# A change to a kernel

A Trainium2 kernel in raw Bass. Each change is traced through the code before it is run; then its result is given, and at the end why.

## The inputs

From the reference program:

~~~python
D_MODEL = 1024
BATCH = 1
SEQ = 256
DEPTH = 2
N_META = 16
BLOCK = 128
N_A_LAYERS = DEPTH // 2
N_B_LAYERS = DEPTH - N_A_LAYERS
CONV_WIDTH = 31
N_HEADS = 8
HEAD_DIM = D_MODEL // (2 * N_HEADS)
V_DIM = 2 * HEAD_DIM
ROT_DIM = HEAD_DIM // 4
ROPE_THETA = 500000.0
PEER_HEADS = 8
PEER_KEYS = 128
PEER_EXPERTS = PEER_KEYS * PEER_KEYS
PEER_HALF = 128
PEER_QDIM = 2 * PEER_HALF
PEER_TOPK = 16
PEER_CHUNK = 128
EPS = 1e-6
N_MIXERS = 3
HEAD_DIM_2 = 64
N_HEADS_2 = D_MODEL // HEAD_DIM_2
D_FF = 4 * D_MODEL
ROPE_THETA_2 = 10000.0
NORM_EPS = 1e-6
NEG_INF = -1e30
NSA_KV_GROUPS = 4
NSA_CMP_LEN = 32
NSA_CMP_STRIDE = 16
NSA_CMP_HIDDEN = 4 * HEAD_DIM_2
NSA_SEL_LEN = 64
NSA_TOP_N = 16
NSA_WINDOW = 512
NSA_SEL_QBLOCK = 32
NSA_FORCE_BONUS = 1000.0
FOX_QBLOCK = 128
SWA_KV_HEADS = 2
SWA_WINDOW = 128
BAND_QBLOCK = 128
N_LAYERS_A = len(range(0, DEPTH, N_MIXERS))
N_LAYERS_B = len(range(1, DEPTH, N_MIXERS))
N_LAYERS_C = len(range(2, DEPTH, N_MIXERS))
def setup_inputs(seed=0):
    out = dict(first_inputs(seed))
    for name, value in second_inputs(seed + 1).items():
        if name != "x":
            out[name + "_2"] = value
    return out
def setup_inputs(seed=0):
    import zlib
    import numpy as np
    out = dict(_drawn_inputs(seed))
    spreads = {}
    factors = {'a_norm_g': 8.0,
     'a_pw1_b': 3.706,
     'a_ln_g': 5.103,
     'a_ln_b': 3.687,
     'kv_norm_g': 6.938,
     'b_norm_g': 8.0,
     'b_lambda_k2': 3.258,
     'b_subln_g': 7.771,
     'f_norm_g': 8.0,
     'f_wq': 3.143,
     'f_subkey1': 3.248,
     'f_subkey2': 3.227,
     'f_u': 3.524,
     'f_v': 3.118,
     'final_norm_g': 5.728}
    for name, (base, spread) in spreads.items():
        noise = np.random.default_rng([zlib.crc32(name.encode()), seed]).standard_normal(out[name].shape)
        drawn = base * np.exp(spread * noise) if base else spread * noise
        out[name] = jnp.asarray(drawn.astype(out[name].dtype))
    for name, factor in factors.items():
        out[name] = (out[name] * factor).astype(out[name].dtype)
    return out
~~~

## The kernel

This version passes the check below. Parts that the changes do not touch are left out, as marked.

~~~python
from contextlib import ExitStack
import numpy as np
import concourse.bass as bass
from concourse import mybir
F32 = mybir.dt.float32
F32R = mybir.dt.float32r
U32 = mybir.dt.uint32
I32 = mybir.dt.int32
ALU = mybir.AluOpType
ACT = mybir.ActivationFunctionType
AX_X = mybir.AxisListType.X
P = 128
D = 1024
NC = D // P
META = 16
SEQ = 256
T0 = META + SEQ
NT = SEQ // P
CONV_W = 31
EPS = 1e-6
HEADS = 8
TOPK = 16
KEYS = 128
LAM_INIT = float(0.8 - 0.6 * np.exp(-0.3 * 1))
NEG = -1e30
# ... lines 26 to 31 left out
NCMP = (SEQ - CMP_L) // CMP_STEP + 1
GROUPS = 4
SCALE = 0.125
# ... lines 35 to 38 left out
NCAND = sum(na * nb for _, na, nb in CAND_ROWS)
# ... lines 40 to 56 left out
STAGES = [
# ... lines 58 to 65 left out
    ("dense", dict(chunks=2 * KEYS - EARLY[0], what="peer", tokens=SEQ, n=KEYS, early=EARLY[0], layer=0, meta=True,
                   finals=NC, joined=True)),
# ... lines 68 to 77 stand in the diff
    ("peer_select", dict(layer=1, tokens=SEQ)),
    ("dense", dict(chunks=2 * KEYS - EARLY[1], what="peer", tokens=SEQ, n=KEYS, early=EARLY[1], layer=1, finals=NC,
                   joined=True)),
# ... lines 81 to 94 left out
    ("norm", dict(gain="norm_g_2", gi=6, tokens=SEQ, squares=NC, of="halves", joined=True)),
    ("dense", dict(chunks=2 * FFC, what="mlp", tokens=SEQ, n=FFC, early=0, layer=0, gi=7, squares=NC, joined=True)),
    ("norm_add", dict(finals=NC // 2, joined=True)),
# ... lines 98 to 109 stand in the diff
        bars += not q.get("joined")
        squares_n += q.get("squares", 0)
# ... lines 112 to 118 left out
        rope_chunks += {"kv_proj": 8, "q_proj": 8, "nsa_proj": 14}.get(kind, 0)
        if kind == "dense":
# ... lines 121 to 129 stand in the diff
            picks += NT
        out.append(s)
# ... lines 132 to 135 left out
def build_program(nc, dram, spill, meta_dram, out):
    stages = lay_out_stages()
    with ExitStack() as ctx:
        def sb(name, shape, dt=F32):
            return ctx.enter_context(nc.sbuf_tensor(name, shape, dt))
        def sem(name):
            return ctx.enter_context(nc.semaphore(name))
        h = sb("h", [P, NC, T0])
        x_hi = sb("x_hi", [P, NC, T0], F32R)
        x_lo = sb("x_lo", [P, NC, T0], F32R)
# ... lines 146 to 159 left out
        small = sb("small", [P, 96])
# ... lines 161 to 167 left out
        banks = ctx.enter_context(nc.psum_tensor("banks", [P, 8, 512], F32))
        cols = {}
        at = 0
# ... lines 171 to 173 left out
        ident, mean_w, iota = cols["ident"], cols["mean_w"], cols["iota"]
# ... lines 175 to 208 left out
        pv.at = max(pv.at, pq.at)
# ... lines 210 to 213 left out
        first = dict(tk, hit=hit0, code=pv(HEADS, NCAND), posf=pv(HEADS, TOPK), ex=pv(HEADS, TOPK))
# ... lines 215 to 217 left out
        pv.at = P * KEYS
        second = dict(tk, hit=pv(HEADS * TOPK, NCAND), code=pv(HEADS, NCAND), posf=pv(HEADS, TOPK), ex=pv(HEADS, TOPK))
# ... lines 220 to 235 left out
        av = Carve()
# ... lines 237 to 244 stand in the diff
        o_sq = av(NT, D)
        mo = o_sq.rearrange("p t n -> p (t n)").rearrange("p (c t) -> p c t", c=NC)
# ... lines 247 to 255 stand in the diff
            set_b[name] = arena[:, at:at + n]
# ... lines 257 to 261 left out
        at = cc_at
# ... lines 263 to 272 left out
        cc.at = (cc.at + 7) // 8 * 8
# ... lines 274 to 282 left out
        cc.at = max(cc.at, fz_end)
        rope_out = Carve(cc.at)(3, SEQ)
        pair_p = cc(3, 2 * SEQ)
        cc.at = (cc.at + 7) // 8 * 8
# ... lines 287 to 290 left out
        cc.at = max(cc.at, blocks_at + 2 * 2 * 2 * SEQ)
# ... lines 292 to 299 left out
        v_at = 4 * NC * SEQ
        fox_v_hi, fox_v_lo = rounded("fox_v_hi", v_at, 2, 8, 2, P), rounded("fox_v_lo", cmp_at, 2, 8, 2, P)
        nsa_v_hi, nsa_v_lo = rounded("nsa_v_hi", v_at, 2, 2, 2, 2, P), rounded("nsa_v_lo", v_at + 16 * P, 2, 2, 2, 2, P)
        mask_r = rounded("mask_r", v_at + 32 * P, 2 * SEQ)
        ident_r = rounded("ident_r", v_at + 32 * P + 2 * SEQ, P)
        assert v_at + 32 * P + 2 * SEQ + P <= 13024
        pair_pT = rounded("pair_pT", blocks_at, 2, 2, 2 * SEQ)
        kc_hi, kc_lo = rounded("kc_hi", cmp_at, 2, 32), rounded("kc_lo", cmp_at + 64, 2, 32)
        vc_hi, vc_lo = rounded("vc_hi", cmp_at + 128, 2, 4, P), rounded("vc_lo", cmp_at + 128 + NC * P, 2, 4, P)
        cmp_pT_hi = rounded("cmp_pT_hi", cmp_at + 128 + 2 * NC * P, 2, SEQ)
        cmp_pT_lo = rounded("cmp_pT_lo", cmp_at + 128 + 2 * NC * P + 2 * SEQ, 2, SEQ)
        decay = nc.alloc_sbuf_tensor_at("decay", [16, 2, 2 * SEQ], F32R, offset=arena_from + 4 * decay_at)
        pair_row_max, pair_neg_max, pair_row_sum, pair_coef_ = (att_small[:, i] for i in range(4))
# ... lines 313 to 325 stand in the diff
        x_scaled, x_hi_ready, x_lo_ready = sem("x_scaled"), sem("x_hi_ready"), sem("x_lo_ready")
# ... lines 327 to 360 left out
        raw_ready, rot_ready, cos_ready, rope_done = (sem(n) for n in ("raw_ready", "rot_ready", "cos_ready", "rope_done"))
# ... lines 362 to 367 left out
        act_ready, gated_ready = sem("act_ready"), sem("gated_ready")
# ... lines 369 to 375 stand in the diff
        pair_scored, pair_max, pair_exp, pair_coef = (sem(n) for n in ("pair_scored", "pair_max", "pair_exp", "pair_coef"))
        pair_scaled, pair_scaled_pool, pair_turned = (sem(n) for n in ("pair_scaled", "pair_scaled_pool", "pair_turned"))
        pair_hi, pair_lo, pair_weighed, out_hi, out_lo = (sem(n) for n in (
# ... lines 379 to 422 left out
            def mark(self, ins):
                ins.then_inc(self.sem, 1)
                self.n += 1
                return self.n
            def join(self, n=None):
                self.eng.wait_ge(self.sem, self.n if n is None else n)
            def link(self, ins):
                self.mark(ins)
                self.join()
# ... lines 432 to 497 left out
        def block_rows(eng, kv):
            src = (kcT, vcT)[kv]
            dst = blocks[kv].rearrange("p l (g c) -> p l g c", g=GROUPS)
            for g in range(GROUPS):
                rows = slice(64 * (g % 2), 64 * (g % 2) + 64)
                tokens = src[rows, g // 2].rearrange("p (c l f) -> p l f c", l=8, f=2)
                for par in range(2):
                    for half in range(2):
                        ins = eng.tensor_tensor(
                            dst[64 * par:64 * par + 64, 8 * half:8 * half + 8, g],
# ... lines 508 to 539 stand in the diff
                sp.dma_start(h[:, 2 * j:2 * j + 2, :], dram["x"][:, 2 * j:2 * j + 2]).then_inc(x_landed[j], 16)
# ... lines 541 to 597 left out
                def store(k, i=None):
                    sp.wait_ge(early_act_ready, plus(e0 + k + 1, i, 4))
                    sp.dma_start(spill[bass.ds(plus(k, i, 4), 1), :, 0:s["tokens"]].rearrange("a p n -> (a p) n"),
                                 early_act[:, k % 4, 0:s["tokens"]]).then_inc(spill_stored[k % 4], 16)
# ... lines 602 to 633 left out
        def _(pe):
# ... lines 635 to 638 left out
            def project(n, bank, tokens, i=None, x_run=None, parts=None):
                tk_ = tok_slice(tokens)
                for half in range(2):
                    pe.wait_ge(lo_ready, plus(2 * n + half + 1, i, 16))
                    for c in range(4):
                        cc_ = 4 * half + c
                        if x_run is not None:
                            pe.wait_ge(x_lo_ready, NC * x_run + cc_ + 1)
                        if parts is not None:
                            pe.wait_ge(parts[0], parts[1] + cc_ + 1)
                        mm = three(banks[:, bank, 0:tokens], lambda w: w[:, half_of(n, half), c * P:(c + 1) * P],
                                   x_hi[:, cc_, tk_], x_lo[:, cc_, tk_], cc_ == 0, cc_ == NC - 1)
                    mm.then_inc(half_used, 1)
# ... lines 652 to 680 left out
            def norm_twice(s):
# ... lines 682 to 688 left out
                spread_rstd(s["su0"] + 2, SEQ, rstd2_col, SEQ).then_inc(rstd_spread, 2)
# ... lines 690 to 699 left out
            def proj(s, tokens):
# ... lines 701 to 707 stand in the diff
# ... lines 708 to 714 left out
                tiles = peer_token_tiles(s["tokens"])
# ... lines 716 to 743 left out
                def turn(i):
                    pe.wait_ge(tile_picks, s["pt0"] + (len(tiles) if i else 1))
                    if i:
                        pe.wait_ge(picks_stored, s["pk0"] + i)
                    elif len(tiles) > NT:
                        pe.wait_ge(meta_x_ready, 1)
                    for j, src in enumerate((pk["k1"], pk["k2"], pk["gate"].rearrange("p a b -> p (a b)"))):
                        mm = pe.transpose(banks[:, 4, j * P:(j + 1) * P], src, ident)
                    mm.then_inc(picks_turned, 1)
# ... lines 753 to 892 left out
            def attend_pairs(s, units):
# ... lines 894 to 925 left out
                def turn(u):
                    pe.wait_ge(pair_scaled, p0 + u + 1)
                    pe.wait_ge(pair_scaled_pool, p0 + u + 1)
                    if u >= 2:
                        pe.wait_ge(pair_lo, p0 + u - 1)
                    for n, at in enumerate((SEQ + P, 0, SEQ)):
                        mm = pe.transpose(banks[:, 2 + u % 2, n * P:(n + 1) * P], pair_p[:, u % 3, at:at + P], ident)
                    mm.then_inc(pair_turned, 1)
                def weigh(u):
                    un = units[u]
                    pe.wait_ge(pair_lo, p0 + u + 1)
                    if un["first"] and un["chunk"] >= 2:
                        pe.wait_ge(out_lo, o0 + un["chunk"] - 1)
                    o = banks[:, 4 + un["chunk"] % 2, 0:SEQ]
                    first = un["first"]
                    if not fox and un["last"]:
                        if u == 3:
                            pe.wait_ge(cmp_pT_ready, 1)
                        pair, r = un["chunk"] // 4, un["chunk"] % 4
                        for v, p in ((vc_hi, cmp_pT_hi), (vc_hi, cmp_pT_lo), (vc_lo, cmp_pT_hi)):
                            pe.matmul(o, v[:, pair, r], p[:, pair], start=False, stop=False, skip_group_check=True)
                    for kt, (vh, vl) in enumerate(un["v"]):
                        at = SEQ if kt == 0 else 0
                        ph, pl = (pair_pT[:, u % 2, i, at:at + SEQ] for i in range(2))
                        for n, (v, p) in enumerate(((vh, ph), (vh, pl), (vl, ph))):
                            mm = pe.matmul(o, v, p, start=first, stop=un["last"] and kt == 1 and n == 2, skip_group_check=True)
                            first = False
                    mm.then_inc(pair_weighed, 1)
# ... lines 954 to 957 left out
                for u in range(len(units) + 3):
# ... lines 959 to 962 left out
                    if 2 <= u < len(units) + 2:
# ... lines 964 to 1012 stand in the diff
                        pe.wait_ge(bank_free, s["bf0"] + m - 3)
                    project(s["n0"] + m, m % 4, SEQ, x_run=s["x0"] - 1 if m == 0 else None)
# ... lines 1015 to 1020 left out
            for s in stages:
# ... lines 1022 to 1033 left out
                    proj_keep(s)
# ... lines 1035 to 1047 stand in the diff
            steps = Steps(act, act_step)
            def square(dst, src, n=1):
                act.activation(dst, src, ACT.Square).then_inc(squares_ready, n)
            def load_root_table():
                act.activation(small[:, 2:3], eps, ACT.Sqrt)
# ... lines 1053 to 1058 left out
            def norm_twice_roots(s):
                act.wait_ge(sum_ready, s["su0"] + 2)
# ... lines 1061 to 1152 left out
                tiles, e0 = peer_token_tiles(s["tokens"]), s["e0"]
# ... lines 1154 to 1161 left out
                    act.wait_ge(tile_scores, s["pt0"] + i + 1)
# ... lines 1163 to 1174 left out
                def store(g):
                    act.wait_ge(spread_summed, s["gg0"] + g + 1)
                    act.activation(arena[:, 256 * g:256 * (g + 1)], banks[:, g % 4, 0:256], ACT.Copy).then_inc(spread_stored, 1)
                def exps(i):
                    act.wait_ge(tops_ready, s["pt0"] + i + 1)
                    ex = tile_tk[i]["ex"]
                    act.activation(ex, ex, ACT.Exp).then_inc(exps_ready, 1)
# ... lines 1182 to 1338 left out
            def attend_pairs(s, units):
# ... lines 1340 to 1347 left out
                def exps(u):
                    act.wait_ge(pair_max, p0 + u + 1)
                    if u >= 3:
                        act.wait_ge(pair_turned, p0 + u - 2)
                    for t, n in enumerate((P, SEQ)):
                        ins = act.activation(pair_p[:, u % 3, t * SEQ:t * SEQ + n], banks[:, u % 2, t * SEQ:t * SEQ + n], ACT.Exp,
                                             bias=pair_neg_max[:, u % 3, t:t + 1], scale=SCALE,
                                             accum_out=pair_row_sum[:, u % 3, t:t + 1])
                    ins.then_inc(pair_exp, 1)
                def round_turned(u):
# ... lines 1358 to 1360 left out
                    act.activation(pair_pT[:, u % 2, 0, P:2 * SEQ], banks[:, 2 + u % 2, 0:3 * P], ACT.Copy).then_inc(pair_hi, 1)
                def round_out(u):
                    c = units[u]["chunk"]
                    act.wait_ge(pair_weighed, p0 + u + 1)
                    act.activation(x_hi[:, c, META:T0], banks[:, 4 + c % 2, 0:SEQ], ACT.Copy).then_inc(out_hi, 1)
                for u in range(len(units) + 4):
# ... lines 1367 to 1372 left out
                    if 2 <= u < len(units) + 2:
# ... lines 1374 to 1414 stand in the diff
                    act.wait_ge(half_used, 2 * (s["n0"] + m + 1))
                    dst = q_hi[:, m] if m < 8 else k_hi[:, m - 8]
                    act.activation(dst, banks[:, m % 4, 0:SEQ], ACT.Copy).then_inc(qk_hi, 1)
# ... lines 1418 to 1420 left out
                act.activation(fz[0:16, 2], fz[0:16, 1], ACT.Ln, bias=1.0).then_inc(forget_abs, 1)
                for m in range(16, 24):
                    follow(split_hi, act, s["n0"] + m)
                    if m == 18:
                        act.wait_ge(decay_split, 1)
                        act.activation(decay[:, 0].rearrange("p (a t) -> p a t", a=2),
                                       fz[0:16, 4].unsqueeze(1).broadcast_to([16, 2, SEQ]), ACT.Copy).then_inc(decay_hi, 1)
# ... lines 1428 to 1437 left out
            for s in stages:
# ... lines 1439 to 1449 left out
                elif kind == "q_proj":
# ... lines 1451 to 1463 stand in the diff
            steps = Steps(dve, dve_step)
# ... lines 1465 to 1527 left out
            def proj_add(s):
                tk_ = tok_slice(s["tokens"])
                for m in range(8):
# ... lines 1531 to 1533 left out
                    if s["bias"]:
                        ins = dve.scalar_tensor_tensor(out=dst, in0=src, scalar=vec("a_pw2_b", 0, m), in1=dst,
# ... lines 1536 to 1556 left out
                tiles = peer_token_tiles(s["tokens"])
                def tops(i):
                    t0, n = tiles[i]
                    k, nh, tk = s["pt0"] + i, tile_heads(t0), tile_tk[i]
# ... lines 1561 to 1563 left out
                    top16(P, lambda m: tile_scores_sb[i][:, m], tk["vals"], tk["idx"], tk["rest"], 2 * nh)\
# ... lines 1565 to 1579 left out
                        dve.wait_ge(tile_scores, s["pt0"] + len(tiles))
# ... lines 1581 to 1586 left out
                    k, nh, tk = s["pt0"] + i, tile_heads(t0), tile_tk[i]
# ... lines 1588 to 1737 left out
            def kv_proj(s):
# ... lines 1739 to 1741 left out
                dve.wait_ge(x_lo_ready, NC * b["x0"])
# ... lines 1743 to 1749 left out
            def q_proj(s):
                for j in range(2):
                    steps.link(dve.tensor_tensor(lam_tmp[:, j], lam_vecs[:, 2 * j], lam_vecs[:, 2 * j + 1], ALU.mult))
                dve.reduce_sum(lam_sum, lam_tmp, AX_X).then_inc(lam_sums, 1)
                rope(s, 8, SEQ, lambda m: qT[:, m], set_b["rope_sin"][:, META:T0])
# ... lines 1755 to 1760 stand in the diff
# ... lines 1761 to 1775 left out
            def nsa_compress(s):
# ... lines 1777 to 1800 left out
            def attend_pairs(s, units):
# ... lines 1802 to 1828 left out
                def maxima(u):
                    dve.wait_ge(pair_scored, p0 + u + 1)
                    steps.link(dve.reduce_max(pair_row_max[:, u % 3], banks[:, u % 2, :].rearrange("p (t k) -> p t k", t=2), AX_X))
                    dve.tensor_scalar(pair_neg_max[:, u % 3], pair_row_max[:, u % 3], -SCALE, None, ALU.mult).then_inc(pair_max, 1)
# ... lines 1833 to 1855 left out
                for u in range(len(units) + 4):
# ... lines 1857 to 1864 left out
                    if 2 <= u < len(units) + 2:
# ... lines 1866 to 1917 stand in the diff
                    hi, lo = (q_hi[:, m], q_lo[:, m]) if m < 8 else (k_hi[:, m - 8], k_lo[:, m - 8])
                    dve.wait_ge(qk_hi, m + 1)
                    dve.tensor_tensor(lo, banks[:, m % 4, 0:SEQ], hi.bitcast(F32), ALU.subtract).then_inc(bank_free, 1)
# ... lines 1921 to 1926 left out
                dve.tensor_scalar(fz[0:16, 4], fz[0:16, 2], -1.0 / SCALE, None, ALU.mult).then_inc(decay_split, 1)
# ... lines 1928 to 1950 left out
            for s in stages:
# ... lines 1952 to 1956 left out
# ... lines 1957 to 1963 stand in the diff
                    for m in range(s["chunks"]):
# ... lines 1965 to 1968 left out
# ... lines 1969 to 1975 stand in the diff
            steps = Steps(pool, pool_step)
            def remainder(s):
                tk_ = tok_slice(s.get("tokens", T0))
                for c in range(NC):
                    pool.wait_ge(x_hi_ready, NC * s["x0"] + c + 1)
                    pool.tensor_tensor(x_lo[:, c, tk_], squares[:, c, tk_], x_hi[:, c, tk_].bitcast(F32), ALU.subtract)\
                        .then_inc(x_lo_ready, 1)
            def presum(s):
                tk_ = tok_slice(s.get("tokens", SEQ))
                for c in range(1, NC - 2):
                    pool.wait_ge(squares_ready, s["sq0"] + c + 1)
                    ins = pool.tensor_tensor(squares[:, 0, tk_], squares[:, 0, tk_], squares[:, c, tk_], ALU.add)
# ... lines 1988 to 1990 left out
            def norm_add(s):
# ... lines 1992 to 2022 left out
            def peer_topk(s):
                tiles = peer_token_tiles(s["tokens"])
                def codes(i):
# ... lines 2026 to 2032 left out
                    for a, na, nb in CAND_ROWS:
                        o = tk["code"][:, :, at:at + na * nb].rearrange("p h (a b) -> p h a b", b=nb)
                        ins = pool.tensor_tensor(o, f[:, :, 0, a:a + na].unsqueeze(3).broadcast_to([P, nh, na, nb]),
# ... lines 2036 to 2038 left out
                def hits(i):
                    k, tk = s["pt0"] + i, tile_tk[i]
# ... lines 2041 to 2043 left out
                    for hd in range(HEADS):
                        code = tk["code"][:, hd].unsqueeze(1).broadcast_to([P, TOPK, NCAND])
                        ins = pool.tensor_tensor(hit4[:, hd], hit4[:, hd], code, ALU.mult)
# ... lines 2047 to 2143 left out
def rope_constants(rotated, half, theta, n_tokens, first=0):
# ... lines 2145 to 2158 left out
    ident = np.eye(P, dtype=np.float32)
    iota = np.broadcast_to(np.arange(P, dtype=np.float32), (P, P))
    tri = np.where(q[None, :] <= q[:, None], 0.0, NEG).astype(np.float32)
# ... lines 2162 to 2172 left out
    return tuple(np.ascontiguousarray(x, dtype=np.float32) for x in (a, b, cc))
def kernel(**inputs):
# ... lines 2175 to 2184 left out
    arrays = {}
# ... lines 2186 to 2191 left out
    arrays["const_c"] = np.concatenate([
        arrays["const_c"], nsa[:, 2560:2608].reshape(NC, P, 48).transpose(1, 0, 2).reshape(P, -1),
        fox[:, 3072:3088].reshape(NC, P, 16).transpose(1, 0, 2).reshape(P, -1)], axis=1)
# ... lines 2195 to 2201 stand in the diff
    pos = g["nsa_cmp_pos_2"][0].reshape(2, 16, 2, 64).transpose(3, 0, 2, 1)
    arrays["cmp_pos"] = np.concatenate([pos, pos], axis=0)
# ... lines 2204 to 2236 left out
    for (kind, k), a in streams.items():
# ... lines 2238 to 2245 left out
~~~

## The check

Each version is built for the chip and then run in the instruction-level simulator with its race detector on. The run must end, and the outputs must be finite and agree with the reference within bounds. A version can fail by a data race, a semaphore race, a deadlock, NaN or inf, wrong values, a read of memory that it has not written, or a refusal by the build. The simulator fills memory that was never written with NaN and refuses most reads of bytes that still belong to an earlier tile.

## Change 1, to the kernel above

~~~diff
--- before.py
+++ after.py
@@ -68,10 +68,8 @@
     ("norm", dict(gain="kv_norm_g", gi=0, tokens=T0, squares=NC, of="pairs", joined=True)),
     ("kv_proj", dict(chunks=16, joined=True)),
     ("norm", dict(gain="b_norm_g", gi=0, tokens=SEQ, of="same", joined=True)),
-    ("q_proj", dict(chunks=8)),
-    ("diff_attn", dict()),
-    ("subln", dict()),
-    ("turn_out", dict()),
+    ("q_proj", dict(chunks=8, joined=True)),
+    ("diff_attn", dict(joined=True)),
     ("proj_add", dict(chunks=8, src="ot", bias=False, tokens=SEQ, squares=NC, joined=True)),
     ("norm", dict(gain="f_norm_g", gi=1, tokens=SEQ, of="added", joined=True)),
     ("peer_query", dict(chunks=16, layer=1, tokens=SEQ)),
@@ -98,12 +96,12 @@
 ]
 def lay_out_stages():
     out, n, seen = [], 0, {}
-    bank_frees = rope_chunks = dense_steps = fused_steps = units = peer_tiles = gate_groups = early = picks = 0
+    bank_frees = rope_chunks = dense_steps = fused_steps = peer_tiles = gate_groups = early = picks = 0
     pairs = pair_chunks = 0
     bars = squares_n = sums = presums = finals = pool_finals = kept = x_runs = 0
     for at, (kind, q) in enumerate(STAGES):
         s = dict(q, kind=kind, at=at, n0=n, k=seen.get(kind, 0), bf0=bank_frees, r0=rope_chunks, d0=dense_steps, a0=fused_steps, e0=early,
-                 u0=units, pt0=peer_tiles, gg0=gate_groups, pk0=picks, bar=bars, sq0=squares_n, su0=sums, ps0=presums, hf0=finals, hp0=pool_finals,
+                 pt0=peer_tiles, gg0=gate_groups, pk0=picks, bar=bars, sq0=squares_n, su0=sums, ps0=presums, hf0=finals, hp0=pool_finals,
                  mo0=kept, x0=x_runs, p0=pairs, o0=pair_chunks)
         seen[kind] = s["k"] + 1
         n += q.get("chunks", 0)
@@ -121,9 +119,8 @@
             dense_steps += q["n"]
             fused_steps += q["n"] - q["early"]
             early += q["early"]
-        units += {"diff_attn": 16}.get(kind, 0)
         pairs += {"nsa_attn": 32, "fox_attn": 16}.get(kind, 0)
-        pair_chunks += NC if kind in ("nsa_attn", "fox_attn") else 0
+        pair_chunks += NC if kind in ("diff_attn", "nsa_attn", "fox_attn") else 0
         if kind == "peer_select":
             peer_tiles += len(peer_token_tiles(q["tokens"]))
             gate_groups += SEQ // 2
@@ -237,8 +234,9 @@
         qT = av(NC, SEQ)
         kT = av(NC, T0)
         v_tok = av(3, D)
-        probs = av(2, 3 * T0)
-        probsT = av(2, 1024)
+        probs = av(3, 2, T0)
+        probsT = av(2, 3 * P)
+        square_out = av(P)
         o_tok = av(NT, D)
         raw = av(2, T0)
         rot = av(2, T0)
@@ -247,9 +245,10 @@
         cb_at = av.at
         const_b = av(sum(n for _, n in CONST_B))
         lam_vecs = av(4, 64)
-        subln_gain = av(P)
+        subln_gain = av(1)
         lam_tmp = av(2, 64)
-        lam_mix = av(P)
+        recips = av(2 * HEADS, 2)
+        ratios = av(2 * HEADS)
         set_b = {}
         at = cb_at
         for name, n in CONST_B:
@@ -313,13 +312,11 @@
         cmp_max, cmp_sum, cmp_coef = (cmp_small[:, i] for i in range(3))
         eps = small[:, 0:1]
         lam_sum, lam_exp, neg_lam = small[:, 2:4], small[:, 4:6], small[:, 6:7]
-        row_max = small[:, 8:16].rearrange("p (a m) -> p a m", a=2)
-        neg_max = small[:, 16:24].rearrange("p (a m) -> p a m", a=2)
-        row_sum = small[:, 24:36].rearrange("p (a m) -> p a m", a=3)
-        coef = small[:, 36:44].rearrange("p (a m) -> p a m", a=2)
+        row_max = small[:, 8:14].rearrange("p (a m) -> p a m", a=3)
+        neg_max = small[:, 16:22].rearrange("p (a m) -> p a m", a=3)
+        row_sum = small[:, 24:30].rearrange("p (a m) -> p a m", a=3)
         sub_ss, sub_root, sub_rstd = (small[:, 44 + 16 * i:60 + 16 * i] for i in range(3))
         scan_ones = small[0:16, 1:2]
-        o_mix = lam_mix
         chunk_landed = [sem(f"chunk_landed{i}") for i in range(CHUNK_SLOTS)]
         hi_ready, lo_ready = sem("hi_ready"), sem("lo_ready")
         half_used = sem("half_used")
@@ -369,7 +366,8 @@
         scores_ready, max_ready, exp_done, turned, turned_stored, av_done, mixed = (sem(n) for n in (
             "scores_ready", "max_ready", "exp_done", "turned", "turned_stored", "av_done", "mixed"))
         out_turned, out_hi_ready = sem("out_turned"), sem("out_hi_ready")
-        sub_squared, sub_root_ready = sem("sub_squared"), sem("sub_root_ready")
+        sub_squared, sub_root_ready, sub_scaled = sem("sub_squared"), sem("sub_root_ready"), sem("sub_scaled")
+        maps_mixed, rest_stored, o_kept = sem("maps_mixed"), sem("rest_stored"), sem("o_kept")
         rope_lo = sem("rope_lo")
         rope_hi, qk_hi, zeros_set, masks_rounded = sem("rope_hi"), sem("qk_hi"), sem("zeros_set"), sem("masks_rounded")
         v_hi_ready, decay_hi, decay_split = sem("v_hi_ready"), sem("decay_hi"), sem("decay_split")
@@ -508,32 +506,11 @@
                             tokens[:, :, par, half:half + NCMP],
                             cmp_pos[rows, kv, par, 8 * half:8 * half + 8].unsqueeze(2).broadcast_to([64, 8, NCMP]), ALU.add)
             return ins
-        def attention_units(kind):
-            units = []
-            def map_(u, i, q, k, nk, bank, col, add):
-                e = probs[:, u % 2, i * T0:i * T0 + nk]
-                return dict(q=q, k=k, nk=nk, bank=bank, col=col, add=add, e=e, i=i)
-            if kind == "diff_attn":
-                for t in range(NT):
-                    for hd in range(HEADS):
-                        u = len(units)
-                        nk = META + P * (t + 1)
-                        maps = [map_(u, c, qT[64 * c:64 * c + 64, hd, t * P:(t + 1) * P], kT[64 * c:64 * c + 64, hd, 0:nk],
-                                     nk, c, 0, [(ident, set_b["tri"], nk - P, P)]) for c in range(2)]
-                        turns, stores, vals = [], [], [[], []]
-                        full = nk // P
-                        for c in range(2):
-                            for kt in range(full + 1):
-                                kn = P if kt < full else META
-                                bank, col = (0, (c * full + kt) * P) if kt < full else (1, c * P)
-                                turns.append((maps[c]["e"][:, kt * P:kt * P + kn], kn, bank, col))
-                                vals[c].append((probsT[0:kn, u % 2, 512 * bank + col:512 * bank + col + P],
-                                                v_tok[0:kn, kt, hd * P:(hd + 1) * P]))
-                        stores = [(P, 0, 2 * full * P), (META, 1, 2 * P)]
-                        units.append(dict(kind=kind, tile=t, maps=maps, turns=turns, stores=stores, values=vals, width=P,
-                                          maxes=[(banks[:, 2 * (u % 2):2 * (u % 2) + 2, 0:nk], 0, 2)],
-                                          out=o_tok[:, t, hd * P:(hd + 1) * P], nmaps=2))
-            return units
+        def diff_unit(u):
+            t, hd = u // HEADS, u % HEADS
+            nk = META + P * (t + 1)
+            keys = [(kt * P, min(P, nk - kt * P)) for kt in range(t + 2)]
+            return t, hd, nk, keys
         @block.sync
         def _(sp):
             for j in range(NC // 2):
@@ -701,7 +678,8 @@
                 for m in range(s["chunks"]):
                     if m >= 4:
                         pe.wait_ge(bank_free, s["bf0"] + m - 3)
-                    project(s["n0"] + m, m % 4, tokens, x_run=s["x0"] - 1 if m == 0 else None)
+                    attended = (out_lo, s["o0"] - NC) if m == 0 and s.get("src") == "ot" else None
+                    project(s["n0"] + m, m % 4, tokens, x_run=s["x0"] - 1 if m == 0 and attended is None else None, parts=attended)
                 if s["kind"] == "proj_add":
                     sum_presummed(s, tokens)
             def proj_keep(s):
@@ -964,49 +942,51 @@
                         turn(u - 2)
                     if u >= 3:
                         weigh(u - 3)
-            def attend(s, units):
-                u0 = s["u0"]
+            def attend_diff(s):
+                n_units = NT * HEADS
                 def scores(u):
+                    t, hd, nk, _ = diff_unit(u)
                     if u >= 2:
-                        pe.wait_ge(exp_done, u0 + u - 1)
-                    for mp in units[u]["maps"]:
-                        o = banks[:, 2 * (u % 2) + mp["bank"], mp["col"]:mp["col"] + mp["nk"]]
-                        mm = pe.matmul(o, mp["q"], mp["k"], start=True, stop=not mp["add"], skip_group_check=True)
-                        for j, (lhsT, rhs, c0, w) in enumerate(mp["add"]):
-                            mm = pe.matmul(o[:, c0:c0 + w], lhsT, rhs, start=False, stop=j == len(mp["add"]) - 1,
-                                           skip_group_check=True)
+                        pe.wait_ge(exp_done, u - 1)
+                    for c in range(2):
+                        o, rows = banks[:, 2 * (u % 2) + c, 0:nk], slice(64 * c, 64 * c + 64)
+                        pe.matmul(o, qT[rows, hd, t * P:(t + 1) * P], kT[rows, hd, 0:nk], start=True, stop=False,
+                                  skip_group_check=True)
+                        mm = pe.matmul(o[:, nk - P:nk], ident, set_b["tri"], start=False, stop=True, skip_group_check=True)
                     mm.then_inc(scores_ready, 1)
                 def turn(u):
-                    pe.wait_ge(exp_done, u0 + u + 1)
-                    if u >= 1:
-                        pe.wait_ge(turned_stored, u0 + u)
-                    for (src, kn, bank, col) in units[u]["turns"]:
-                        mm = pe.transpose(banks[0:kn, 4 + bank, col:col + P], src, ident)
+                    pe.wait_ge(maps_mixed, u + 1)
+                    for kt, (k0, kn) in enumerate(diff_unit(u)[3]):
+                        at = kt * P if kn == P else 2 * P
+                        mm = pe.transpose(banks[0:kn, 4 + u % 2, at:at + P], probs[:, u % 3, 0, k0:k0 + kn], ident)
                     mm.then_inc(turned, 1)
                 def weigh(u):
-                    pe.wait_ge(turned_stored, u0 + u + 1)
+                    _, hd, _, keys = diff_unit(u)
+                    pe.wait_ge(turned_stored, u + 1)
+                    pe.wait_ge(rest_stored, u + 1)
                     if u >= 2:
-                        pe.wait_ge(mixed, u0 + u - 1)
-                    for i, parts in enumerate(units[u]["values"]):
-                        for j, (lhsT, v) in enumerate(parts):
-                            w = units[u]["width"]
-                            mm = pe.matmul(banks[:, 6 + u % 2, i * w:(i + 1) * w], lhsT, v, start=j == 0,
-                                           stop=j == len(parts) - 1, skip_group_check=True)
+                        pe.wait_ge(sub_squared, u - 1)
+                        pe.wait_ge(o_kept, u - 1)
+                    for kt, (k0, kn) in enumerate(keys):
+                        at = kt * P if kn == P else 2 * P
+                        mm = pe.matmul(banks[:, 6 + u % 2, 0:P], probsT[0:kn, u % 2, at:at + P], v_tok[0:kn, kt, hd * P:(hd + 1) * P],
+                                       start=kt == 0, stop=kn < P, skip_group_check=True)
                     mm.then_inc(av_done, 1)
-                for u in range(len(units) + 2):
-                    if u < len(units):
+                pe.wait_ge(rope_done, s["r0"])
+                for u in range(n_units + 3):
+                    if u < n_units:
                         scores(u)
-                    if 1 <= u <= len(units):
-                        turn(u - 1)
-                    if u >= 2:
-                        weigh(u - 2)
-            def turn_out(s):
-                for i in range(NT):
-                    for half in range(2):
-                        for c in range(4 * half, 4 * half + 4):
-                            mm = pe.transpose(banks[:, 2 * i + half, (c % 4) * P:(c % 4 + 1) * P],
-                                              o_tok[:, i, c * P:(c + 1) * P], ident)
-                        mm.then_inc(out_turned, 1)
+                    if 2 <= u < n_units + 2:
+                        turn(u - 2)
+                    if u >= 3:
+                        weigh(u - 3)
+                for half in range(2):
+                    for t in range(NT):
+                        pe.wait_ge(sub_scaled, 2 * half + t + 1)
+                        for hd in range(4 * half, 4 * half + 4):
+                            at = (hd % 2) * SEQ + t * P
+                            mm = pe.transpose(banks[:, hd // 2, at:at + P], o_tok[:, t, hd * P:(hd + 1) * P], ident)
+                    mm.then_inc(out_turned, 1)
             def fox_proj(s):
                 for m in range(16):
                     if m >= 4:
@@ -1035,13 +1015,13 @@
                 elif kind == "peer_query":
                     proj(s, s["tokens"])
                 elif kind == "diff_attn":
-                    attend(s, attention_units(kind))
+                    attend_diff(s)
                 elif kind in ("nsa_attn", "fox_attn"):
                     attend_pairs(s, pair_units(kind))
                 else:
                     dict(peer_select=peer_select, dense=dense, kv_proj=kv_proj, q_proj=q_proj,
-                         nsa_proj=nsa_proj, nsa_compress=nsa_compress, turn_out=turn_out, fox_proj=fox_proj,
-                         subln=lambda s: None, conv_taps=lambda s: None, norm_add=lambda s: None)[kind](s)
+                         nsa_proj=nsa_proj, nsa_compress=nsa_compress, fox_proj=fox_proj,
+                         conv_taps=lambda s: None, norm_add=lambda s: None)[kind](s)
                 end_stage(pe, s)
         @block.scalar
         def _(act):
@@ -1374,41 +1354,44 @@
                         round_turned(u - 2)
                     if u >= 4 and units[u - 4]["last"]:
                         round_out(u - 4)
-            def attend(s, units):
-                u0 = s["u0"]
+            def attend_diff(s):
+                n_units = NT * HEADS
+                def exps(u):
+                    nk = diff_unit(u)[2]
+                    act.wait_ge(max_ready, u + 1)
+                    if u >= 3:
+                        act.wait_ge(turned, u - 2)
+                    for c in range(2):
+                        ins = act.activation(probs[:, u % 3, c, 0:nk], banks[:, 2 * (u % 2) + c, 0:nk], ACT.Exp,
+                                             bias=neg_max[:, u % 3, c:c + 1], scale=SCALE, accum_out=row_sum[:, u % 3, c:c + 1])
+                    ins.then_inc(exp_done, 1)
                 def store(u):
-                    act.wait_ge(turned, u0 + u + 1)
+                    full = (u // HEADS + 1) * P
+                    act.wait_ge(turned, u + 1)
                     if u >= 2:
-                        act.wait_ge(av_done, u0 + u - 1)
-                    for rows, bank, width in units[u]["stores"]:
-                        ins = act.activation(probsT[0:rows, u % 2, 512 * bank:512 * bank + width],
-                                             banks[0:rows, 4 + bank, 0:width], ACT.Copy)
-                    ins.then_inc(turned_stored, 1)
-                for u in range(len(units) + 1):
-                    if u < len(units):
-                        act.wait_ge(max_ready, u0 + u + 1)
-                        if u >= 2:
-                            act.wait_ge(turned, u0 + u - 1)
-                        if u >= 3:
-                            act.wait_ge(mixed, u0 + u - 2)
-                        for mp in units[u]["maps"]:
-                            i = mp["i"]
-                            ins = act.activation(mp["e"], banks[:, 2 * (u % 2) + mp["bank"], mp["col"]:mp["col"] + mp["nk"]],
-                                                 ACT.Exp, bias=neg_max[:, u % 2, i:i + 1], scale=SCALE,
-                                                 accum_out=row_sum[:, u % 3, i:i + 1])
-                        ins.then_inc(exp_done, 1)
+                        act.wait_ge(av_done, u - 1)
+                    act.activation(probsT[:, u % 2, 0:full], banks[:, 4 + u % 2, 0:full], ACT.Copy).then_inc(turned_stored, 1)
+                def square_sum(u):
+                    act.wait_ge(av_done, u + 1)
                     if u >= 1:
-                        store(u - 1)
-            def subln(s):
-                act.wait_ge(sub_squared, 1)
+                        act.wait_ge(sub_squared, u)
+                    act.activation(square_out, banks[:, 6 + u % 2, 0:P], ACT.Square, scale=recips[:, u, 0:1],
+                                   accum_out=sub_ss[:, u:u + 1]).then_inc(sub_squared, 1)
+                for u in range(n_units + 3):
+                    if u < n_units:
+                        exps(u)
+                    if u == n_units:
+                        load_root_table()
+                    if 2 <= u < n_units + 2:
+                        store(u - 2)
+                    if u >= 3:
+                        square_sum(u - 3)
+                act.wait_ge(sub_squared, n_units)
                 act.activation(sub_root, sub_ss, ACT.Sqrt, bias=eps, scale=1.0 / P).then_inc(sub_root_ready, 1)
-            def turn_out(s):
-                for i in range(NT):
-                    for half in range(2):
-                        act.wait_ge(out_turned, 4 * s["k"] + 2 * i + half + 1)
-                        act.activation(x_hi[:, 4 * half:4 * half + 4, META + i * P:META + (i + 1) * P],
-                                       banks[:, 2 * i + half, :].rearrange("p (c t) -> p c t", c=4), ACT.Copy)\
-                           .then_inc(out_hi_ready, 1)
+                for b in range(4):
+                    act.wait_ge(out_turned, b // 2 + 1)
+                    act.activation(x_hi[:, 2 * b:2 * b + 2, META:T0], banks[:, b, :].rearrange("p (c t) -> p c t", c=2), ACT.Copy,
+                                   scale=subln_gain).then_inc(out_hi, 2)
             def fox_proj(s):
                 for m in range(16):
                     follow(split_hi, act, s["n0"] + m)
@@ -1451,13 +1434,13 @@
                     rope(s, s["n0"], 8, SEQ)
                     diff_lambda()
                 elif kind == "diff_attn":
-                    attend(s, attention_units(kind))
+                    attend_diff(s)
                 elif kind in ("nsa_attn", "fox_attn"):
                     attend_pairs(s, pair_units(kind))
                 else:
                     dict(conv_in=conv_in, peer_select=peer_select, dense=dense, kv_proj=kv_proj,
-                         nsa_proj=nsa_proj, nsa_compress=nsa_compress, turn_out=turn_out, fox_proj=fox_proj,
-                         subln=subln, norm_add=lambda s: None, conv_taps=conv_taps_)[kind](s)
+                         nsa_proj=nsa_proj, nsa_compress=nsa_compress, fox_proj=fox_proj,
+                         norm_add=lambda s: None, conv_taps=conv_taps_)[kind](s)
                 end_stage(act, s)
         @block.vector
         def _(dve):
@@ -1755,6 +1738,7 @@
                 dve.wait_ge(lam_exps, 1)
                 steps.link(dve.tensor_tensor(neg_lam, lam_exp[:, 1:2], lam_exp[:, 0:1], ALU.subtract))
                 steps.link(dve.tensor_scalar(neg_lam, neg_lam, -LAM_INIT, None, ALU.add))
+                steps.link(dve.tensor_scalar(subln_gain, subln_gain, 1.0 - LAM_INIT, None, ALU.mult))
             def nsa_proj(s):
                 dve.wait_ge(consts_c_landed, 80)
                 tk_ = tok_slice(SEQ)
@@ -1866,52 +1850,56 @@
                         turned_rest(u - 2)
                     if u >= 4 and units[u - 4]["last"]:
                         out_rest(u - 4)
-            def attend(s, units):
-                u0 = s["u0"]
+            def attend_diff(s):
+                n_units = NT * HEADS
+                def maxima(u):
+                    nk = diff_unit(u)[2]
+                    dve.wait_ge(scores_ready, u + 1)
+                    steps.link(dve.reduce_max(row_max[:, u % 3], banks[:, 2 * (u % 2):2 * (u % 2) + 2, 0:nk], AX_X))
+                    dve.tensor_scalar(neg_max[:, u % 3], row_max[:, u % 3], -SCALE, None, ALU.mult).then_inc(max_ready, 1)
                 def mix(u):
-                    un = units[u]
-                    n, w = un["nmaps"], un["width"]
-                    part = lambda i: banks[:, 6 + u % 2, i * w:(i + 1) * w]
-                    cf, sums = coef[:, u % 2, 0:n], row_sum[:, u % 3, 0:n]
-                    dve.wait_ge(av_done, u0 + u + 1)
-                    steps.link(dve.reciprocal(cf, sums))
-                    steps.link(dve.tensor_tensor(cf[:, 1:2], cf[:, 1:2], neg_lam, ALU.mult))
-                    steps.link(dve.tensor_scalar(o_mix, part(1), cf[:, 1:2], None, ALU.mult))
-                    ins = dve.scalar_tensor_tensor(out=un["out"], in0=part(0), scalar=cf[:, 0:1], in1=o_mix,
-                                                   op0=ALU.mult, op1=ALU.add)
-                    ins.then_inc(mixed, 1)
-                for u in range(len(units) + 2):
-                    if u < len(units):
-                        un = units[u]
-                        dve.wait_ge(scores_ready, u0 + u + 1)
-                        if u >= 2:
-                            dve.wait_ge(exp_done, u0 + u - 1)
-                        for src, c0, n in un["maxes"]:
-                            steps.mark(dve.reduce_max(row_max[:, u % 2, c0:c0 + n], src, AX_X))
-                        steps.join()
-                        n = un["nmaps"]
-                        dve.tensor_scalar(neg_max[:, u % 2, 0:n], row_max[:, u % 2, 0:n], -SCALE, None, ALU.mult)\
-                           .then_inc(max_ready, 1)
+                    nk = diff_unit(u)[2]
+                    dve.wait_ge(exp_done, u + 1)
+                    steps.link(dve.reciprocal(recips[:, u], row_sum[:, u % 3]))
+                    steps.link(dve.tensor_scalar(ratios[:, u:u + 1], recips[:, u, 1:2], row_sum[:, u % 3, 0:1], neg_lam,
+                                                 ALU.mult, ALU.mult))
+                    first, second = (probs[:, u % 3, c, 0:nk] for c in range(2))
+                    dve.scalar_tensor_tensor(out=first, in0=second, scalar=ratios[:, u:u + 1], in1=first,
+                                             op0=ALU.mult, op1=ALU.add).then_inc(maps_mixed, 1)
+                def store_rest(u):
+                    dve.wait_ge(turned, u + 1)
                     if u >= 2:
-                        mix(u - 2)
-            def subln(s):
-                o3 = o_tok.rearrange("p t (h e) -> p (t h) e", h=HEADS)
-                sq3 = o_sq.rearrange("p t (h e) -> p (t h) e", h=HEADS)
-                full = [P, NT * HEADS, P]
-                steps.link(dve.tensor_tensor(sq3, o3, o3, ALU.mult))
-                dve.reduce_sum(sub_ss, sq3, AX_X).then_inc(sub_squared, 1)
+                        dve.wait_ge(av_done, u - 1)
+                    dve.tensor_copy(probsT[0:META, u % 2, 2 * P:3 * P], banks[0:META, 4 + u % 2, 2 * P:3 * P]).then_inc(rest_stored, 1)
+                def keep_out(u):
+                    t, hd = diff_unit(u)[0:2]
+                    dve.wait_ge(av_done, u + 1)
+                    dve.tensor_scalar(o_tok[:, t, hd * P:(hd + 1) * P], banks[:, 6 + u % 2, 0:P], recips[:, u, 0:1], None, ALU.mult)\
+                       .then_inc(o_kept, 1)
+                for u in range(n_units + 3):
+                    if u < n_units:
+                        maxima(u)
+                    if 1 <= u < n_units + 1:
+                        mix(u - 1)
+                    if 2 <= u < n_units + 2:
+                        store_rest(u - 2)
+                    if u >= 3:
+                        keep_out(u - 3)
                 dve.wait_ge(sub_root_ready, 1)
                 steps.link(dve.reciprocal(sub_rstd, sub_root))
-                steps.link(dve.tensor_scalar(lam_tmp.rearrange("p a b -> p (a b)"), subln_gain, 1.0 - LAM_INIT, None, ALU.mult))
-                steps.link(dve.tensor_tensor(o3, o3, sub_rstd.unsqueeze(2).broadcast_to(full), ALU.mult))
-                steps.link(dve.tensor_tensor(o3, o3, lam_tmp.rearrange("p a b -> p (a b)").unsqueeze(1).broadcast_to(full), ALU.mult))
-            def turn_out(s):
-                for i in range(NT):
-                    for half in range(2):
-                        cs, ts = slice(4 * half, 4 * half + 4), slice(META + i * P, META + (i + 1) * P)
-                        dve.wait_ge(out_hi_ready, 4 * s["k"] + 2 * i + half + 1)
-                        dve.tensor_tensor(x_lo[:, cs, ts], banks[:, 2 * i + half, :].rearrange("p (c t) -> p c t", c=4),
-                                          x_hi[:, cs, ts].bitcast(F32), ALU.subtract)
+                dve.wait_ge(o_kept, n_units)
+                for half in range(2):
+                    for t in range(NT):
+                        o = o_tok[:, t, half * 512:(half + 1) * 512].rearrange("p (h e) -> p h e", e=P)
+                        at = t * HEADS + 4 * half
+                        dve.tensor_tensor(o, o, sub_rstd[:, at:at + 4].unsqueeze(2).broadcast_to([P, 4, P]), ALU.mult)\
+                           .then_inc(sub_scaled, 1)
+                for b in range(4):
+                    dve.wait_ge(out_hi, 2 * b + 2)
+                    dve.scalar_tensor_tensor(out=x_lo[:, 2 * b:2 * b + 2, META:T0],
+                                             in0=banks[:, b, :].rearrange("p (c t) -> p c t", c=2), scalar=subln_gain,
+                                             in1=x_hi[:, 2 * b:2 * b + 2, META:T0].bitcast(F32),
+                                             op0=ALU.mult, op1=ALU.subtract).then_inc(out_lo, 2)
             def fox_proj(s):
                 for m in range(16):
                     follow(split_lo, dve, s["n0"] + m)
@@ -1957,7 +1945,7 @@
                 elif kind == "norm_add":
                     norm_add(s)
                 elif kind == "diff_attn":
-                    attend(s, attention_units(kind))
+                    attend_diff(s)
                 elif kind in ("nsa_attn", "fox_attn"):
                     attend_pairs(s, pair_units(kind))
                 elif kind in ("proj_keep", "peer_query"):
@@ -1969,7 +1957,7 @@
                 else:
                     dict(conv_in=conv_in, layernorm=layernorm, peer_select=peer_select, dense=dense,
                          kv_proj=kv_proj, q_proj=q_proj, nsa_proj=nsa_proj, nsa_compress=nsa_compress,
-                         fox_proj=fox_proj, subln=subln, proj_add=proj_add, turn_out=turn_out)[kind](s)
+                         fox_proj=fox_proj, proj_add=proj_add)[kind](s)
                 end_stage(dve, s)
         @block.gpsimd
         def _(pool):
@@ -2195,7 +2183,7 @@
     arrays["forget_b"] = g["fox_b_f_2"].reshape(16, 1)
     lam = np.stack([g[f"b_lambda_{n}"][0] for n in ("q1", "k1", "q2", "k2")])
     arrays["lam_vecs"] = np.repeat(lam[None], P, axis=0)
-    arrays["subln_gain"] = np.repeat(g["b_subln_g"], P, axis=0)
+    arrays["subln_gain"] = g["b_subln_g"].reshape(P, 1)
     w2 = g["nsa_cmp_w2_2"][0].reshape(2, 2, P, 64)
     arrays["cmp_w2"] = w2.transpose(2, 0, 1, 3)
     arrays["cmp_w2d"] = np.concatenate([w2[0], w2[0]], axis=2).transpose(1, 0, 2)
~~~

### Trace

1. Hunks in order.
   - STAGES: `q_proj` becomes joined, `subln` and `turn_out` go, and `diff_attn` becomes joined.
   - `lay_out_stages`: `u0` goes; `pair_chunks` also counts NC for `diff_attn`.
   - Arena: `probs` (3,2,T0), `probsT` (2,3P), new `square_out`, `recips`, `ratios`; `subln_gain` shrinks to one column.
   - `small`: triple-buffered `row_max`, `neg_max`, `row_sum`.
   - Semaphores `sub_scaled`, `maps_mixed`, `rest_stored`, `o_kept` are new.
   - `proj`: waits on `out_lo` for `src == "ot"`.
   - PE, ACT, DVE: `attend_diff` on banks 0-7. DVE's `q_proj` scales `subln_gain`. Host: gain is (P,1).

2. Space. `probs` was 2*816 = 1632 words and is now 3*2*272 = 1632. `probsT` falls from 2048 to 768. `square_out` adds 128. The tail loses 127 + 128 and gains 32 + 16. The arena carve shrinks. `cb_at` moves down 1152 words, and the lines that time the constant DMAs are left out. In `small`, the columns are 8:14, 16:22, 24:30 and 44:92, which are disjoint.

3. Does losing the `q_proj` barrier expose qT, kT or tri? PE does `pe.wait_ge(rope_done, s["r0"])`. `r0` is 8 + 8 = 16 at `diff_attn`, so every key and query chunk is covered. Their projection banks 0-3 have been consumed before the final rope result. DVE's rope reads `set_b["rope_sin"]`. The precise constant wait is left out. For `v_tok`, the producer is left out. If it is ACT or DVE, the `turned_stored` and `rest_stored` increments come later on those strict FIFO queues, so the first `weigh` is covered.

4. Units. u=0: t=0, nk=144, keys (0,128),(128,16). u=8: t=1, nk=272, keys (0,128),(128,128),(256,16). u=15 is the same with hd=7. The short part always goes to column 256. ACT copies `0:full`, 128 or 256 columns, and DVE copies rows 0:16 of columns 256:384. Every element that `weigh` reads is written. Matmul starts at kt=0 and stops at the 16-row key part, so the group is well formed.

5. Are the score buffers safe? `scores(2)` writes banks 0,1 after `exp_done` 1. That followed `max_ready` 1, so both readers of unit 0 are done. `exps(3)` reuses slot 0 after `turned` 1. Turn 0 waited for `maps_mixed` 1, so DVE has finished with `probs` and `row_sum`. `maxima(3)` rewrites `neg_max` slot 0 after `mix(1)` waited for `exp_done` 2, so ACT has read it.

6. Turned banks. `turn(2)` writes bank 4 in iteration 4. In iteration 3, `weigh(0)` waited for `turned_stored` 1 and `rest_stored` 1, so both reads of bank 4 are finished. `store(2)` and `store_rest(2)` rewrite `probsT` slot 0 after `av_done` 1. The last trip, u=15, follows the same distances. Output bank 6 is rewritten by `weigh(2)` after `sub_squared` 1 and `o_kept` 1. No write overlaps a read.

7. Do two readers meet in one bank? ACT's `store` reads `banks[:, 4 + u % 2, 0:full]` while DVE's `store_rest` reads `banks[0:META, 4 + u % 2, 2 * P:3 * P]`, both released by `turned`. Likewise `square_sum` and `keep_out` both wait for `av_done, u + 1` and read bank 6 + u%2. The Trainium skill's PSUM page says that ScalarE and VectorE reads in the same bank and quadrant collide on silicon, reads against reads included. Nothing orders these pairs. The check is run in the simulator, and the code does not show whether its race detector treats two reads as a conflict. No bytes change in either pair. This stays open as a real hardware hazard.

8. Arithmetic. `ratios` is s0/s1 times `neg_lam`. The in-place instruction forms e0 + e1*ratio, and multiplying the result by 1/s0 gives e0/s0 + neg_lam*e1/s1. That is the former mix. In `square_sum`, Square with `scale=recips[:, u, 0:1]` sums the squares of that same normalized output. `sub_root` divides by 128 and adds eps.
   The two pointer scalars of `ratios` are both fp32. Each dependent DVE instruction follows a `steps.link`. `square_out` is reused only after `sub_squared` reaches u.

9. Deadlock? In iteration 3, PE issues `scores(3)`, which needs exp 1, then `turn(1)`, which needs mix 1 from DVE iteration 2, then `weigh(0)`, which needs stores from iteration 2. ACT needs `maxima(3)`, then `turned` 2, then `av_done` 1. DVE needs `scores(3)`, `exp_done` 3, `turned` 2, `av_done` 1. Each has its producer earlier or at the same iteration without a cycle. At u=16 the scores and exponentials cease, and the remaining trips 16-18 finish units 14 and 15, then 13 through 15 of `weigh`.

10. Root table: `load_root_table` writes `small[:, 2:3]`, an alias of `lam_sum`. DVE reads only `neg_lam` afterwards, and DVE's wait on `lam_exps` puts ACT's earlier lambda exponentials before the `max_ready` counts that ACT waits for. All 16 `exps` have been issued, so the table switch does not interrupt them. `sub_root` then waits for `sub_squared` 16.

11. Output turn. DVE increments `sub_scaled` for (half,t) = (0,0),(0,1),(1,0),(1,1), values 1-4. PE waits for exactly 2*half+t+1. Head hd goes to bank hd//2, column (hd%2)*256 + t*128. ACT bank b waits for `out_turned` b//2+1 and writes chunks 2b,2b+1. After transposition the partition is e, so the (P,1) gain scales the correct feature.
    DVE waits for `out_hi` 2b+2 before reading the same bank, then writes gain*value minus the rounded part. Here the readers are ordered.
    ACT reads the scaled gain only after `out_turned`, which follows `sub_scaled` and the linked gain scaling. The gain's DMA wait is left out. The Trainium skill allows a per-partition scale on ACTIVATE, and does not say that Copy excludes it.

12. Joined projection. `diff_attn` has o0=0; `proj_add` has o0=8. At m=0 the wait is `out_lo` 0+c+1. For c=0, value 2 means bank 0 and both chunks are complete, so PE may overwrite bank 0. By c=7 the count is 8, so banks 1-3 are free for m=1-3. Later pair attention starts at base 8, matching eight `out_hi` and `out_lo` counts from this stage. `out_hi` is raised only by ACT's compute instructions and `out_lo` only by DVE's, so no different increments can meet their waits.
    x_hi and x_lo's earlier PE readers and Pool writer finished before `rope_done`.

13. Weighing: all write/read reuse and semaphore totals shown agree. The riskiest new access is the unordered ACT and DVE read pair on banks 4-7. Their reuse closes with `pe.wait_ge(sub_squared, u - 1)` and `pe.wait_ge(o_kept, u - 1)` for banks 6-7, and with the two stored waits for banks 4-5. Read against read remains the main failure candidate (a bank conflict). Smaller risks are the moved constant region's hidden load timing and the pointer-scaled Copy. The forecast is a pass, with B the leading alternative.

Verdict before the run: it passes the check (chance of passing: 73 in 100).

### Result

The version failed with a data race.

~~~text
PsumBankConflict: PSUM bank conflict (core 0): DVE READ(banks) and the earlier Activation READ(banks) both use PSUM bank 4, partitions 0-31, and nothing orders them: the earlier instruction is Activation instruction #1203 and engine DVE is only synchronized with Activation instructions through #1200.
Prior Instruction I-15013 : ACT Activation wait:S[turned]>=1 out=[dt.float32@arena_set+8928:[[32768, 128], [1, 128]]] in=[dt.float32@banks_set+2048:[[4096, 128], [1, 128]], 0, 1, 0] func=ActivationFunctionType.Copy  update:S[turned_stored]++1
Current Instruction I-20989 : DVE TensorCopy wait:S[turned]>=1 out=[dt.float32@arena_set+9184:[[32768, 16], [1, 128]]] in=[dt.float32@banks_set+2304:[[4096, 16], [1, 128]]]  update:S[rest_stored]++1
~~~

## Trying a fix

Step 7 found this pair: Activation #1203 is `store(0)` and the DVE TensorCopy is `store_rest(0)`, both released by `turned` >= 1 on bank 4. A repair must order or remove every such pair, including `square_sum` and `keep_out`, which share `av_done` on banks 6 and 7.

~~~diff
--- before.py
+++ after.py
@@ -1868,5 +1868,5 @@
                                              op0=ALU.mult, op1=ALU.add).then_inc(maps_mixed, 1)
                 def store_rest(u):
-                    dve.wait_ge(turned, u + 1)
+                    dve.wait_ge(turned_stored, u + 1)
                     if u >= 2:
                         dve.wait_ge(av_done, u - 1)
@@ -1874,5 +1874,5 @@
                 def keep_out(u):
                     t, hd = diff_unit(u)[0:2]
-                    dve.wait_ge(av_done, u + 1)
+                    dve.wait_ge(sub_squared, u + 1)
                     dve.tensor_scalar(o_tok[:, t, hd * P:(hd + 1) * P], banks[:, 6 + u % 2, 0:P], recips[:, u, 0:1], None, ALU.mult)\
                        .then_inc(o_kept, 1)
~~~

Each DVE read now follows ACT's completed read of the same bank, and ACT itself waited for `turned` or `av_done`, so the PE write remains ordered. In trip u, ACT's `store(u-2)` and `square_sum(u-3)` need only `maxima(u)` and DVE work of earlier trips, so no wait cycle appears. No count or space total changes. The pointer-scaled Copy and the left-out constant waits could still hide a fault, which keeps the forecast below certainty. Chance of passing: 84 in 100.

The patched version failed with a data race.

~~~text
RaceCondition: Single-core race (core 0)
WRITE(arena) without proper synchronization with prior op WRITE(nsa_v_lo_56) which is Pool instruction #501, but this WRITE is only synchronized with Pool instructions through #499.
Prior Instruction I-25488 :  PL Memset out=[dt.float32@nsa_v_lo_56_set:[[2048, 128], [1, 2048]]] mode=Const constant=0 
Current Instruction I-16255 : ACT Activation wait:S[half_used]>=1074 out=[dt.float32@arena_set+11872:[[32768, 128], [1, 256]]] in=[dt.float32@banks_set:[[4096, 128], [1, 256]], 0, 1, 0] func=ActivationFunctionType.Copy  update:S[raw_ready]++1
~~~

### A second try, on top of the first

The first fault is gone: no PSUM conflict is reported, and an arena race that it hid now shows. Pool #501 zeroes `nsa_v_lo`, at `v_at + 16 * P` = 10240 and 2048 words long, so it ends at 12288. The unordered ACT Copy writes 256 words at 11872. Recounted, `qT`, `kT` and `v_tok` end at 7296, `probs` at 8928, `probsT` at 9696, `square_out` at 9824 and `o_tok` at 11872, where `raw` now begins. Before change 1 `raw` began at 13024, the bound in the rounded tiles' assert. The smaller `probsT`, less `square_out`, moved it down 1152 words. The Copy is likely the rope of `nsa_proj`, running beside the zeroing. `raw` and what follows need their old base; an added wait would not stop the values overwriting each other.

~~~diff
--- before.py
+++ after.py
@@ -239,4 +239,5 @@
         square_out = av(P)
         o_tok = av(NT, D)
+        av.at = max(av.at, 13024)
         raw = av(2, T0)
         rot = av(2, T0)
~~~

`raw`, `rot`, `o_sq` and `const_b` return to their old addresses, 13024, 13568, 14112 and 16160, clear of every rounded tile under the assert. The tail after `const_b` stays shorter than before change 1, so the space total does not grow. `o_tok` ends at 11872, inside the span the attention tiles had before. No semaphore count moves. The remaining risk is a later fault or wrong values that the race hid, such as in the scaled output copies. Chance of passing: 86 in 100.

The patched version passed the check.

The pass confirms both patches together. The run of the first patch already reported no PSUM conflict, and a pass does not show which left-out stage wrote `raw`. The patched version was not run on a chip. It cures both faults, giving up the overlap of the paired reads and 1152 words of packing. "an added wait would not stop the values overwriting each other" is too strong: that holds if the zeroing comes first, and the order of use is left out. Naming `nsa_proj` was a guess. "`raw` and what follows need their old base" is also too strong: the printed tiles that the assert bounds end at 12928, so the old base clears them but is not shown to be the only one. The body of `rounded` is left out, so these addresses read its second argument as a word offset in the arena, as the assert does. The assert's 13024 should be tied to the start of `raw`.

## Why change 1 failed

The rule for the first fault comes from the Trainium skill's PSUM page: ScalarE and VectorE may not access one bank and quadrant at once, reads against reads included, whichever columns they take. Before the change ACT alone read the turned banks and DVE alone read banks 6 and 7.

The rule for the second is that arena tiles placed by fixed offset share bytes with carved ones without any order, so a carved tile may move only onto bytes that no tile live with it holds, and where waits order its uses against those of any other tile on them. Before the change `raw` began exactly at the bound in `assert v_at + 32 * P + 2 * SEQ + P <= 13024`. That line compares the rounded tiles with a number and not with `raw`, so it still held when `raw` moved below it.

A chip can be harmed by the first fault too when the reads overlap: the page reports measured ACT-read against DVE-read collisions with error 1004 and mostly wrong data. This kernel was not run on a chip.

The trace in hindsight. Step 7 found the exact pair, and the pair on banks 6 and 7, and cited the right rule. It then assumed the detector might ignore it: "the code does not show whether its race detector treats two reads as a conflict". The check runs with the race detector on, the cited rule includes reads, and step 7 had already found that "Nothing orders these pairs". "No bytes change" therefore closed nothing, and step 13 turned a certain missing order into 73 for a pass. In the patched version DVE's read waits for ACT's in both pairs.

Step 2 counted the shift of 1152 words and followed it only to `cb_at` and the constant DMAs. The same shift moved `raw` to 11872 and `rot` to 12416, while `nsa_v_lo` covers 10240 to 12288, `mask_r` 12288 to 12800 and `ident_r` 12800 to 12928. The first failing run stopped before it could show this, and the run of the first patch showed that the overlap with `nsa_v_lo` matters. The patched version starts `raw` at 13024 again. Step 13's "all write/read reuse and semaphore totals shown agree" is therefore false: the printed offsets show that the moved `raw` and `rot` share bytes with these tiles, and no step compared them.

To carry over. When a change splits the evacuation or reading of a PSUM bank between ScalarE and VectorE, compare bank and 32-partition quadrant, not columns, and require an order even between two reads released by the same semaphore value. When a carve changes size, recount the start of every tile behind it against the tiles placed by fixed offset, because an assert on a literal bound does not move with them.
